# A change to a kernel

A Trainium2 kernel in Tile. Each change is traced through the code before it is run; then its result is given, and at the end why.

## The inputs

From the reference program:

~~~python
D_MODEL = 1024
BATCH = 1
SEQ = 512
DEPTH = 1
RET_HEADS = 4
RET_QK_DIM = 128
RET_V_DIM = 256
RET_CHUNK = 128
RET_QK_WIDTH = RET_HEADS * RET_QK_DIM
RET_V_WIDTH = RET_HEADS * RET_V_DIM
ROPE_BASE = 10000.0
SGU_GROUPS = 4
SGU_GROUP_DIM = 256
SGU_CHUNK = 128
SGU_WIDTH = SGU_GROUPS * SGU_GROUP_DIM
IN_WIDTHS = (RET_QK_WIDTH, RET_QK_WIDTH, RET_V_WIDTH, RET_V_WIDTH, SGU_WIDTH, SGU_WIDTH, D_MODEL, D_MODEL)
IN_WIDTH = 7168
IN_SPLITS = (512, 1024, 2048, 3072, 4096, 5120, 6144)
PEER_HEADS = 8
PEER_N_KEYS = 128
PEER_N_EXPERTS = PEER_N_KEYS * PEER_N_KEYS
PEER_KEY_DIM = 256
PEER_HALF = PEER_KEY_DIM // 2
PEER_TOPK = 16
PEER_TOKEN_BLOCK = 128
N_MOD = 6
EPS = 1e-6
kernel_name = "hybrid_retention_sgu_peer_block"
_first_inputs = setup_inputs
_narrow_inputs = setup_inputs
~~~

The reference program's inputs, by name, type and shape:

~~~text
x: float32 [1, 512, 1024]
c: float32 [1, 1024]
w_ada: float32 [1, 1024, 6144]
b_ada: float32 [1, 6144]
norm1_g: float32 [1, 1024]
w_in: float32 [1, 1024, 7168]
ret_gn_g: float32 [1, 1024]
sgu_ln_g: float32 [1, 1024]
sgu_ln_b: float32 [1, 1024]
sgu_w: float32 [1, 4, 128, 128]
sgu_b: float32 [1, 4, 128]
w_ret_out: float32 [1, 1024, 1024]
w_sgu_out: float32 [1, 1024, 1024]
w_out: float32 [1, 1024, 1024]
norm2_g: float32 [1, 1024]
peer_w_q: float32 [1, 1024, 2048]
peer_sub_keys: float32 [1, 8, 2, 128, 128]
peer_u: float32 [1, 16384, 1024]
peer_v: float32 [1, 16384, 1024]
final_g: float32 [1024]
~~~

## The kernel

This version passes the check below. Parts that the changes do not touch are left out, as marked.

~~~python
from contextlib import ExitStack
import numpy as np
import concourse.bass as bass
import concourse.tile as tile
from concourse import mybir
from concourse._compat import with_exitstack
from concourse.masks import make_identity
F32 = mybir.dt.float32
F32R = mybir.dt.float32r
F16 = mybir.dt.float16
BF16 = mybir.dt.bfloat16
I32 = mybir.dt.int32
U32 = mybir.dt.uint32
AF = mybir.ActivationFunctionType
OP = mybir.AluOpType
AX = mybir.AxisListType
S, D = 512, 1024
NT = S // 128
ND = D // 128
H = 4
PH = 8
NHP = 2 * PH
K = 16
NA = 3
TP = 128 * NA
HC = 64
TA = TP - HC
EPS = 1e-6
CAND = 16 + 7 * 8 + 8
NEG = -3.0e38
TB = 32
TO = 16
# ... lines 33 to 39 stand in the diff
        self.nc, self.pool, self.units = nc, pool, []
        self.ra, self.sa = 5, 3
        self.nd = self.ns = self.ng = 0
        self.raw, self.hl = {}, {}
        self.plain = set()
    def add(self, ap, prep=None, plain=False):
        self.units.append((ap, prep))
        if plain:
            self.plain.add(len(self.units) - 1)
    def dma(self, upto):
        while self.nd < min(upto, len(self.units)):
            t = self.pool.tile([128, 1024], F32, name="raw", tag="raw", bufs=5)
            self.nc.sync.dma_start(t, self.units[self.nd][0])
            self.raw[self.nd] = t
            self.nd += 1
    def prep(self, k):
        ap, f = self.units[k]
        if f is not None:
            f(self.raw[k])
            self.units[k] = (ap, None)
    def split(self, upto):
        while self.ns < min(upto, len(self.units)):
            k = self.ns
            self.dma(k + 1)
            if k in self.plain:
                self.ns += 1
                continue
            self.prep(k)
            r = self.raw.pop(k)
            h = self.pool.tile([128, 1024], F32R, name="wh", tag="wh", bufs=4)
            l = self.pool.tile([128, 1024], F32R, name="wl", tag="wl", bufs=4)
            self.nc.scalar.copy(h, r)
            if k + 1 in self.raw:
                self.prep(k + 1)
            self.nc.vector.tensor_tensor(l, r, h.bitcast(F32), op=OP.subtract)
            self.hl[k] = (h, l)
            self.ns += 1
    def get(self):
        k = self.ng
        self.ng += 1
        self.dma(k + self.ra)
        self.split(k + self.sa)
        self.split(k + 1)
        return self.raw.pop(k) if k in self.plain else self.hl.pop(k)
def plan():
    steps, bq, dq, pend = [], [], [], []
    t = {"P": 0.0, "V": 0.0, "n": 0, "credit": 0.0, "go": False}
    def ahead():
        while pend and pend[0][0] <= t["P"]:
            _, st, c = pend.pop(0)
            steps.append(st)
            t["P"] += c
        steps.append(("U", t["n"]))
        t["n"] += 1
        t["P"] += 4.35
        if t["go"]:
            t["credit"] += GPU
    def pump():
        while (bq or dq) and t["V"] <= t["P"] + 6.0:
            if t["credit"] >= 1.0:
                t["credit"] -= 1.0
                steps.append(("gather",))
                t["V"] += 1.3
                continue
            st, c, after = (bq or dq).pop(0)
            while len(pend) > 1:
                steps.append(pend[0][1])
# ... lines 107 to 113 stand in the diff
                pend.append((t["V"] + 1.0, after[0], after[1]))
    def score(hp):
        steps.append(("score", hp))
        t["P"] += 0.9
        dq.append((("st1", hp), 3.2, None))
        if hp % 2:
            dq.append((("st2", hp // 2), 3.4, None))
# ... lines 121 to 126 stand in the diff
    ahead()
    for g in range(4):
        for u in range(4):
            if g and u:
                score(4 * (g - 1) + u)
# ... lines 132 to 146 stand in the diff
        dq.append((("list", i, 1), 4.2 if i else 4.8, (("listT", i), 0.8)))
    dq.append((("wstart",), 0.0, None))
    for b in range(TA // TO):
        dq.append((("oh", b), 4.6, (("wmm", b), 1.8)))
    while bq or dq:
        pump()
        if bq or dq:
            ahead()
    while pend:
        ahead()
    for _ in range(t["n"] % 2):
        ahead()
    return steps, t["n"]
@with_exitstack
def block_kernel(ctx: ExitStack, tc: tile.TileContext, a, out, dbg=None):
    nc = tc.nc
    V, A, P, T = nc.vector, nc.scalar, nc.gpsimd, nc.tensor
    def pool(name, bufs=1, side=None, space=None):
        kw = {} if space is None else {"space": space}
        return tc.tile_pool(name=name, bufs=bufs, side=side, reuse_waits="tile", **kw) if space is None \
            else tc.tile_pool(name=name, bufs=bufs, **kw)
    def dump(name, ap, slot=None):
        if dbg is not None and name in dbg:
            nc.sync.dma_start(dbg[name] if slot is None else dbg[name][slot], ap)
    psum = ctx.enter_context(pool("psum", bufs=8, space=bass.MemoryType.PSUM))
    cp = ctx.enter_context(pool("cp"))
    dr = ctx.enter_context(pool("dr", space=bass.MemoryType.DRAM))
    ctx.enter_context(tc.manual_schedule())
# ... lines 175 to 177 left out
    def small(p, shape, dt=F32, tag="sm"):
# ... lines 179 to 181 left out
    def rsqrt(p, dst, src, n, mul, tag):
# ... lines 183 to 185 left out
        A.activation(w, src, AF.Sqrt, scale=mul, bias=epsb)
        V.tensor_scalar(m, src, mul, EPS, op0=OP.mult, op1=OP.add)
        V.reciprocal(r, w)
# ... lines 189 to 193 left out
        V.tensor_scalar(w, w, -0.5, 1.5, op0=OP.mult, op1=OP.add)
        V.tensor_tensor(dst, w, r, op=OP.mult)
    wt = ctx.enter_context(pool("wt"))
    big_p = ctx.enter_context(pool("big"))
    tmp2_cm = pool("tmp2"); tmp2 = tmp2_cm.__enter__()
    tmp_cm = pool("tmp"); tmp = tmp_cm.__enter__()
    def big(shape, dt, name):
        return big_p.tile(shape, dt, name=name, tag="big", bufs=6)
# ... lines 202 to 212 left out
    def ada_dma(k, where=None, eng=None):
        ada_raw[k] = []
        for h in range(2):
            t = where[:, h] if where is not None else tmp.tile([128, 4, 256], F32, name="ada", tag="ada", bufs=4)
            (eng or P).dma_start(t, a["w_ada"][k, h])
            ada_raw[k].append(t)
    def ada_acc(k):
        acc = [tmp.tile([128, 256], F32, name="acc%d" % h, tag="acc", bufs=4) for h in range(2)]
        raw = ada_raw.pop(k)
        for j in range(4):
            for h in range(2):
# ... lines 224 to 226 left out
                else:
                    V.scalar_tensor_tensor(acc[h], raw[h][:, j, :], cT[:, kc:kc + 1], acc[h], op0=OP.mult, op1=OP.add)
        V.tensor_tensor(acc[0], acc[0], acc[1], op=OP.add)
        return acc[0]
    mod = cp.tile([128, 4, 8], F32, name="mod")
    def ada_sum(acc, which, d, gcol):
# ... lines 233 to 236 left out
        V.tensor_tensor(b, ps[:, 0:2], cols[:, gcol + 1:gcol + 3, d], op=OP.add)
        V.tensor_scalar(mod[:, 2 * which + 1, d:d + 1], mod[:, 2 * which + 1, d:d + 1], 1.0, cols[:, gcol, d:d + 1],
                        op0=OP.add, op1=OP.mult)
    gates = cp.tile([128, 2, D], F32, name="gates")
    def gate_sum(acc, which, q):
# ... lines 242 to 244 left out
        V.tensor_tensor(g, ps[:, 0:256], g, op=OP.add)
    GQ, GK, GV, GG, GU, GSV, GA, GB = 0, 1, 2, 4, 6, 8, 10, 12
    ws = Stream(nc, wt)
    def add_group(w, g):
        for u in range(4):
            ws.add(w[g, u])
    def add_two(w, prep=None):
        for u in range(4):
            for g in range(2):
                ws.add(w[g, u], None if prep is None else (lambda r, g=g: prep(r, g)))
# ... lines 255 to 264 left out
    def gate_prep(r, g):
        V.tensor_tensor(r.rearrange("p (a n) -> p a n", a=2), r.rearrange("p (a n) -> p a n", a=2),
                        gates[:, 0:1, g * 512:(g + 1) * 512].to_broadcast([128, 2, 512]), op=OP.mult)
# ... lines 268 to 272 left out
    while ia < NAH or jf < NCH:
        if jf < NCH and (jf < NAH + PRE or (jf - NAH - PRE) * (NAH - 6) < ia * (NCH - NAH - PRE)):
            items.append((jf, True))
            jf += 1
        else:
            items.append((ia, False))
            ia += 1
    for st in steps:
        if st[0] == "U":
            ws.add(a["uT"][st[1]], plain=True)
        elif st[0] == "q":
            ws.add(a["w_q"][st[1], st[2]])
    for i in range(PRE):
        ws.add(a["uT"][items[i][0]])
    for i in range(NCH):
        if PRE <= i + LA < NCH and items[i + LA][1]:
            ws.add(a["uT"][items[i + LA][0]])
        ws.add(a["v"][items[i][0] * 128:(items[i][0] + 1) * 128, :])
    def unit_mm(mode, u, wH, wL, sH, sL, targets, dds=(0, 1)):
        wH = wH.rearrange("p (a n) -> p a n", a=2)
        wL = wL.rearrange("p (a n) -> p a n", a=2)
        for ps, b in targets:
            ab = slice(b * 128, (b + 1) * 128)
# ... lines 296 to 306 left out
    def gemm(mode, sH, sL, evict, hooks=None, tiles=(0, 1, 2, 3)):
        banks = {}
        for u in range(4):
            wH, wL = ws.get()
# ... lines 311 to 317 left out
    xn = big([128, NT, D], F32, "xn")
    stage = [big([128, 2, 2, 4, 256], F32, "stage") for _ in range(3)]
# ... lines 320 to 322 left out
    ws.dma(1)
    ada_dma(1, stage[0][:, 1], nc.sync)
    ws.dma(2)
    for k in range(2, 6):
        ada_dma(k, stage[k // 2][:, k % 2], nc.sync)
        if k < 5:
            ws.dma(k + 1)
# ... lines 330 to 334 left out
    for t in range(NT):
        scr = tmp2.tile([128, D], BF16, name="scr4", tag="t2", bufs=5)
        A.activation(scr, xn[:, t, :], AF.Square, accum_out=ss[:, t:t + 1])
    rsqrt(cp, rs, ss, NT, 1.0 / D, "rq")
# ... lines 339 to 343 left out
    hH = big([128, ND, S], F32R, "hH")
    hL = big([128, ND, S], F32R, "hL")
# ... lines 346 to 353 left out
    def to_hT(d, ps):
        w = tmp2.tile([128, S], F32, name="ht", tag="t2", bufs=5)
        A.activation(w, ps, AF.Identity, bias=mod[:, 0, d:d + 1], scale=mod[:, 1, d:d + 1])
        A.copy(hH[:, d, :], w)
        V.tensor_tensor(hL[:, d, :], w, hH[:, d, :].bitcast(F32), op=OP.subtract)
# ... lines 359 to 363 left out
    def warm_up(n):
        for _ in range(n):
            T.matmul(warm[:, 0:128], ones, ident, start=True, stop=True)
    warm_up(50)
    ws.ra, ws.sa = 0, 0
# ... lines 369 to 383 left out
    ws.split(1)
    st_c(0)
    ws.split(2)
    for d in range(ND):
        st_b(d + 1)
        st_a(d + 2)
        ws.split(d + 3)
        if d == 3:
            ws.dma(10)
        st_c(d + 1)
        if d == 0:
            banks0 = [(bank(), b) for b in range(4)]
            banks1 = [(bank(), b) for b in range(2)]
            ws.dma(6)
            for k in (6, 7):
                ada_dma(k, None, nc.sync)
                ws.dma(k + 1)
        if d % 2 == 0:
            wu = [ws.get(), ws.get()]
        for (wH, wL), bs in zip(wu, (banks0, banks1)):
            unit_mm("nat", d // 2, wH, wL, hH, hL, bs, dds=(d % 2,))
    lnr = big([128, 2, D], F32, "lnr")
    svg = big([128, NT, D], F32, "svg")
    nc.sync.dma_start(lnr[:, 0, :], a["ln_g"].to_broadcast([128, D]))
    nc.sync.dma_start(lnr[:, 1, :], a["ln_b"].to_broadcast([128, D]))
    nc.sync.dma_start(rope, a["rope"])
    nc.sync.dma_start(wsT, a["wsT"])
    nc.sync.dma_start(bsb, a["sgu_b"].to_broadcast([128, 512]).rearrange("p (g t) -> p g t", g=4))
    nc.sync.dma_start(gates[:, 0, :], a["b_ada"][2:3, :].to_broadcast([128, D]))
    nc.sync.dma_start(gates[:, 1, :], a["b_ada"][5:6, :].to_broadcast([128, D]))
    ws.dma(12)
    for g in range(4):
        P.affine_select(wsT[:, g, :], wsT[:, g, :], pattern=[[1, 128]], compare_op=OP.is_ge, fill=0.0,
# ... lines 417 to 419 left out
    ws.ra, ws.sa = 5, 3
# ... lines 421 to 428 left out
    def ada_bg():
        if ada_wait:
# ... lines 431 to 433 left out
            elif k < 20:
# ... lines 435 to 441 left out
        ada_wait.append((k, ada_acc(k)))
# ... lines 443 to 448 left out
    def ln_stats():
        for t in range(NT):
            st = tmp.tile([128, 2, 6], F32, name="st", tag="st", bufs=2)
# ... lines 452 to 455 left out
    def ln_apply(t):
        v = svg[:, t, :]
        V.scalar_tensor_tensor(v, v, mv[:, t, 0:1], lnr[:, 0, :], op0=OP.subtract, op1=OP.mult)
        V.scalar_tensor_tensor(v, v, lrs[:, t:t + 1], lnr[:, 1, :], op0=OP.mult, op1=OP.add)
    qk = big([128, 2, H, S], F32, "qk")
    def ev_rope(w):
        def f(b, ps):
            x = ps.rearrange("p (h d) -> p h d", h=H)
            x1, x2 = x[:, :, 0:64], x[:, :, 64:128]
            cb = rope[:, b, 0:1, :].to_broadcast([128, H, 64])
            sb = rope[:, b, 1:2, :].to_broadcast([128, H, 64])
            r = tmp2.tile([128, H, 128], F32, name="rr", tag="t2", bufs=5)
            u = tmp.tile([128, H, 64], F32, name="ru", tag="ru", bufs=2)
            V.tensor_tensor(r[:, :, 0:64], x1, cb, op=OP.mult)
            V.tensor_tensor(u, x2, sb, op=OP.mult)
            V.tensor_tensor(r[:, :, 0:64], r[:, :, 0:64], u, op=OP.subtract)
            u = tmp.tile([128, H, 64], F32, name="ru", tag="ru", bufs=2)
            V.tensor_tensor(r[:, :, 64:128], x1, sb, op=OP.mult)
            V.tensor_tensor(u, x2, cb, op=OP.mult)
            V.tensor_tensor(r[:, :, 64:128], r[:, :, 64:128], u, op=OP.add)
            pend.append((w, b, r))
        return f
    pend = []
    def rope_tr():
# ... lines 480 to 483 left out
        A.copy(qk[:, w, :, b * 128:(b + 1) * 128], ps.rearrange("p (h t) -> p h t", h=H))
    yH = yL = None
    mixed = {}
    def mix(cc):
# ... lines 488 to 492 left out
        m = tmp2.tile([128, NT, 128], F32, name="mx", tag="t2", bufs=5)
        V.tensor_tensor(m, ps.rearrange("p (n t) -> p n t", n=NT), bsb[:, g:g + 1, :].to_broadcast([128, NT, 128]),
                        op=OP.add)
        mixed[cc] = m
    def split_y(cc):
        m = mixed.pop(cc).rearrange("p n t -> p (n t)")
        A.copy(yH[:, cc, :], m)
        V.tensor_tensor(yL[:, cc, :], m, yH[:, cc, :].bitcast(F32), op=OP.subtract)
    def ev_u(g):
        def f(b, ps):
            cc = 4 * g + b
            u = tmp2.tile([128, S], F32, name="ug", tag="t2", bufs=5)
# ... lines 505 to 515 left out
    yH = big([128, ND, S], F32R, "yH")
    yL = big([128, ND, S], F32R, "yL")
# ... lines 518 to 526 left out
    brb = big([128, ND, S], F32, "brb")
# ... lines 528 to 542 left out
    def dec_load(h):
        dec[h] = tmp.tile([128, S], F32, name="dec", tag="dec", bufs=2)
        P.dma_start(dec[h], a["decay"][h])
    def scores(h):
        p = tmp.tile([128, 1024], F32, name="PT", tag="ada", bufs=4)
        p2 = tmp.tile([128, 256], F32, name="PT2", tag="pt2", bufs=3)
# ... lines 549 to 558 left out
    v = big([128, NT, D], F32, "v")
    def ev_v(g):
        def f(b, ps):
            A.copy(v[:, b, g * 512:(g + 1) * 512], ps)
        return f
    z = big([128, NT, D], F32, "z")
    hmv = cp.tile([128, NT, H, 2], F32, name="hmv")
    hrs = cp.tile([128, NT, H], F32, name="hrs")
    def pv(i, hp):
        ps = bank()
        for hh in range(2):
            h = 2 * hp + hh
# ... lines 571 to 573 left out
        A.copy(z[:, i, hp * 512:(hp + 1) * 512], ps)
        for hh in range(2):
            st = tmp.tile([128, 2, 6], F32, name="st", tag="st", bufs=2)
            V.bn_stats(st[:, 0, :], ps[:, hh * 256:(hh + 1) * 256])
            V.bn_aggr(hmv[:, i, 2 * hp + hh, :], st[:, 0, :])
# ... lines 579 to 581 left out
    def hn_apply(i):
        for h in range(H):
            zz = z[:, i, h * 256:(h + 1) * 256]
            V.tensor_scalar(zz, zz, hmv[:, i, h, 0:1], hrs[:, i, h:h + 1], op0=OP.subtract, op1=OP.mult)
# ... lines 586 to 591 left out
    def ev_g(g):
        def f(b, ps):
            s_ = tmp2.tile([128, 512], F32, name="sg", tag="t2", bufs=5)
# ... lines 595 to 598 left out
    def zT(cc):
# ... lines 600 to 604 left out
        V.scalar_tensor_tensor(zL[:, cc, :], ps, gc, zH[:, cc, :].bitcast(F32), op0=OP.mult, op1=OP.subtract)
# ... lines 606 to 614 left out
    zH = big([128, ND, S], F32R, "zH")
    zL = big([128, ND, S], F32R, "zL")
    sga = None
    def ev_ga(g):
        def f(b, ps):
            nonlocal sga
            if sga is None:
                sga = big([128, ND, S], F32, "sga")
# ... lines 623 to 628 left out
    mH = big([128, ND, S], F32R, "mH")
    mL = big([128, ND, S], F32R, "mL")
    def ev_ret(g):
        def f(b, ps):
            dm = 4 * g + b
            w = tmp2.tile([128, S], F32, name="mg", tag="t2", bufs=5)
            V.tensor_tensor(w, ps, sga[:, dm, :], op=OP.mult)
            V.tensor_tensor(w, w, brb[:, dm, :], op=OP.add)
            A.copy(mH[:, dm, :], w)
            V.tensor_tensor(mL[:, dm, :], w, mH[:, dm, :].bitcast(F32), op=OP.subtract)
# ... lines 639 to 648 left out
    kp = ctx.enter_context(pool("kp", side="right"))
    tk_cm = pool("tk", side="right"); tkp = tk_cm.__enter__()
    x2 = big([128, NT, D], F32, "x2")
    xn2 = big([128, NT, D], F32, "xn2")
    x2d = dr.tile([NT, 128, D], F32, name="x2d")
# ... lines 654 to 657 left out
    bk = [[bank() for _ in range(4)] for _ in range(2)]
    last = []
    for u in range(4):
        for g in range(2):
            if u >= 2:
                ws.sa = 0
            w = ws.get()
            if u < 2:
                unit_mm("nat", u, w[0], w[1], mH, mL, [(bk[g][b], b) for b in range(NT)])
            else:
                last.append((u, g, w))
# ... lines 669 to 671 left out
    def x2_tile(t):
        for g in range(2):
            xx = x2[:, t, g * 512:(g + 1) * 512]
            V.tensor_tensor(xx, bk[g][t], xx, op=OP.add)
        P.dma_start(x2d[t], x2[:, t, :])
        A.activation(xn2[:, t, :], x2[:, t, :], AF.Square, accum_out=ss2[:, t:t + 1])
    def xn2_tile(t):
        rsqrt(kp, rs2[:, t:t + 1], ss2[:, t:t + 1], 1, 1.0 / D, "r2")
        V.tensor_scalar(xn2[:, t, 0:512], x2[:, t, 0:512], rs2[:, t:t + 1], None, op0=OP.mult)
        A.activation(xn2[:, t, 512:1024], x2[:, t, 512:1024], AF.Copy, scale=rs2[:, t:t + 1])
    h2H = big([128, ND, S], F32R, "h2H")
    h2L = big([128, ND, S], F32R, "h2L")
    h2B = kp.tile([128, D], F32, name="h2B")
    h2d = dr.tile([HC, D], F32, name="h2d")
    def h2w(t):
        if t < NA:
            return h2F[:, :, t * 128:(t + 1) * 128]
        return x2[:, t, :].rearrange("p (d t) -> p d t", d=ND)
    def h2_tile(t):
        w = h2w(t)
        pq = []
        for q in range(2):
            ps = bank()
            pq.append(ps)
# ... lines 696 to 698 left out
        for q in range(2):
            for i in range(4):
                d = 4 * q + i
                pi = pq[q][:, i * 128:(i + 1) * 128]
                if q:
                    V.tensor_scalar(w[:, d, :], pi, mod[:, 3, d:d + 1], mod[:, 2, d:d + 1], op0=OP.mult, op1=OP.add)
                else:
                    A.activation(w[:, d, :], pi, AF.Identity, bias=mod[:, 2, d:d + 1], scale=mod[:, 3, d:d + 1])
    def h2_split(t):
        ts = slice(t * 128, (t + 1) * 128)
        w = h2w(t)
        for q in range(2):
            dq = slice(4 * q, 4 * q + 4)
            A.copy(h2H[:, dq, ts], w[:, dq, :])
            V.tensor_tensor(h2L[:, dq, ts], w[:, dq, :], h2H[:, dq, ts].bitcast(F32), op=OP.subtract)
        if t in (0, NA):
            for q in range(2):
# ... lines 716 to 718 left out
                if t:
                    A.copy(h2B[:, q * 512:(q + 1) * 512], ps)
                else:
                    hc = xn2[:HC, 0, q * 512:(q + 1) * 512]
                    A.copy(hc, ps[:HC, :])
# ... lines 724 to 727 left out
    for t in range(NA):
        x2_mm(t + 1)
        if t < NA - 1:
# ... lines 731 to 734 left out
        else:
            ws.split(ws.ng + 1)
            h2_tile(t)
            h2_split(t)
            ws.split(ws.ng + 2)
            x2_tile(t + 1)
            xn2_tile(t + 1)
    ws.sa = 3
    def chain_b():
        h2_tile(NA)
        h2_split(NA)
    sd = dr.tile([NAH // 2, 128, 2, TA], F32, name="sd")
    sp_t = [None]
    def u_mm(parts=((0, TA),)):
        h, l = ws.get()
# ... lines 750 to 752 left out
        for p, q in parts:
            for d in range(ND):
                cs = slice(HC + p, HC + q)
# ... lines 756 to 759 left out
    def ahead(c):
        r = ws.get().rearrange("p (d k) -> p d k", d=ND)
# ... lines 762 to 765 left out
        if c % 2 == 0:
            sp_t[0] = kp.tile([128, 2, TA], F32, name="spl", tag="spl", bufs=2)
# ... lines 768 to 770 left out
    keysT, qp = None, None
    MV = tkp.tile([128, NT, NHP, K], F32, name="MV")
    MI = tkp.tile([128, NT, NHP, K], U32, name="MI")
    CT = tkp.tile([128, NT, PH, K], F32, name="CT")
    CI = tkp.tile([128, NT, PH, K], U32, name="CI")
# ... lines 776 to 787 left out
    def stage1(sets):
        top16([(MV[:, t, hp, :], MI[:, t, hp, :], x, tkp.tile([128, 128], F32, name="wk", tag="wk", bufs=4))
               for t, hp, x in sets])
    def stage2(sets):
        r = []
        for t, h in sets:
            c = tkp.tile([128, CAND], F32, name="cand", tag="cand", bufs=3)
            wk = tkp.tile([128, CAND], F32, name="cwk", tag="cwk", bufs=3)
            s1, s2 = MV[:, t, 2 * h, :], MV[:, t, 2 * h + 1, :]
            V.tensor_scalar(c[:, 0:16], s2, s1[:, 0:1], None, op0=OP.add)
            V.tensor_tensor(c[:, 16:72].rearrange("p (r c) -> p r c", c=8),
                            s1[:, 1:8].rearrange("p (r o) -> p r o", o=1).to_broadcast([128, 7, 8]),
                            s2[:, 0:8].rearrange("p (o c) -> p o c", o=1).to_broadcast([128, 7, 8]), op=OP.add)
            V.tensor_scalar(c[:, 72:CAND], s1[:, 8:16], s2[:, 0:1], None, op0=OP.add)
            r.append((CT[:, t, h, :], CI[:, t, h, :], c, wk))
        top16(r)
    qn, qs, s_a = [0], {}, {}
    def q_unit(g, u):
        nonlocal qbanks
        w = ws.get()
# ... lines 808 to 810 left out
        if u == 3:
            for ps, b in qbanks:
                q = qp[:, (qn[0] % 4) * 512:(qn[0] % 4 + 1) * 512]
                qn[0] += 1
                A.copy(q, ps)
                qs[4 * g + b] = q
    qbanks = None
    def score(hp):
        q = qs.pop(hp)
        ps = bank()
        for t in range(NT):
            T.matmul(ps[:, t * 128:(t + 1) * 128], q[:, t * 128:(t + 1) * 128], keysT[:, hp, :], start=True, stop=True)
        i = hp % 15
        s = (qp[:, 2048 + i * TP:2048 + (i + 1) * TP] if i < 5 else lt[:, (i - 5) * TP:(i - 4) * TP])
        s = s.rearrange("p (t n) -> p t n", t=NA)
        A.copy(s, ps[:, :TP].rearrange("p (t n) -> p t n", t=NA))
        A.copy(s_b[:, hp, :], ps[:, TP:S])
        s_a[hp] = s
    NJ = PH * K
    IN = kp.tile([128, 128], F16, name="IN")
    P.iota(IN, pattern=[[1, 128]], base=0, channel_multiplier=0, allow_small_or_imprecise_dtypes=True)
    E_IDX = kp.tile([128, NJ], U32, name="eidx")
    gB = kp.tile([128, NJ], F32, name="gB")
    HJ = NJ // 2
# ... lines 835 to 838 left out
    def prep(tiles, g, st):
        n = len(tiles)
        t0 = tiles[0]
        w = n * NJ
        ii = qp[:, 0:w].bitcast(I32)
        pf, fi, u = (qp[:, i * st:i * st + w] for i in range(1, 4))
        ib = qp[:, 4 * st:4 * st + w].bitcast(BF16).rearrange("p (h w j) -> p h w j", w=2, j=K)
        sm = qp[:, 5 * st:5 * st + n * PH]
        def v3(x):
            return x.rearrange("p (h j) -> p h j", j=K)
        x = CT[:, t0:t0 + n].rearrange("p t h j -> p (t h) j")
        gv = v3(g)
        A.copy(pf, CI[:, t0:t0 + n].rearrange("p t h j -> p (t h j)"))
        V.tensor_tensor(gv, x, x[:, :, 0:1].to_broadcast([128, n * PH, K]), op=OP.subtract)
        A.activation(g, g, AF.Exp)
        V.tensor_scalar(ii, pf, 8.0, 8.0, op0=OP.max, op1=OP.subtract)
        V.tensor_scalar(ii, ii, 3, None, op0=OP.arith_shift_right)
        V.tensor_copy(fi, ii)
        V.tensor_scalar(u, fi, 1.0, 8.0, op0=OP.min, op1=OP.mult)
        V.scalar_tensor_tensor(pf, fi, -8.0, pf, op0=OP.mult, op1=OP.add)
        V.tensor_reduce(sm, gv, axis=AX.X, op=OP.add)
        V.tensor_tensor(pf, pf, u, op=OP.subtract)
        V.reciprocal(sm, sm)
        V.scalar_tensor_tensor(u, fi, 8.0, pf, op0=OP.is_ge, op1=OP.mult)
        V.tensor_tensor(ib[:, :, 0, :], v3(fi), v3(u), op=OP.add)
        V.tensor_tensor(ib[:, :, 1, :], v3(pf), v3(u), op=OP.subtract)
        V.tensor_tensor(gv, gv, sm.rearrange("p (h o) -> p h o", o=1).to_broadcast([128, n * PH, K]), op=OP.mult)
        return ib.rearrange("p h w j -> p (h w j)")
    def resolve_a(t, ib, lt):
        e = lt[:, 0:2048].bitcast(BF16).rearrange("p (i q) -> p i q", i=K)
        mx = lt[:, 2048:4096].bitcast(BF16)
        A.copy(mx.rearrange("p (i q j) -> p i q j", i=K, j=K),
               MI[:, t].rearrange("p q (i o) -> p i q o", o=1).to_broadcast([128, K, NHP, K]))
        for i in range(K):
            V.tensor_scalar(e[:, i, :], ib, float(i), None, op0=OP.is_equal)
    def resolve_b(lt, k1, k2):
        e = lt[:, 0:2048].bitcast(BF16).rearrange("p (i q) -> p i q", i=K)
        mx = lt[:, 2048:4096].bitcast(BF16)
        ef = e.rearrange("p i q -> p (i q)")
        V.tensor_tensor(ef, ef, mx, op=OP.mult)
        n = 2 * NJ * K // 2
        while n > 2 * NJ:
            V.tensor_tensor(ef[:, 0:n], ef[:, 0:n], ef[:, n:2 * n], op=OP.add)
            n //= 2
        ev = e.rearrange("p i (h w j) -> p i h w j", w=2, j=K)
        for w, dst in ((0, k1), (1, k2)):
            V.tensor_tensor(dst.rearrange("p (h j) -> p h j", h=PH), ev[:, 0, :, w, :], ev[:, 1, :, w, :], op=OP.add)
    gA = ibA = None
    kk = {}
    def soft():
        nonlocal gA, ibA
        gA = qp[:, 2624:2624 + NA * NJ]
        ibA = prep(range(NA), gA, 512)
    def lists(t, part):
        if part == 0:
            resolve_a(t, ibA[:, t * 2 * NJ:(t + 1) * 2 * NJ], lt)
            return
        o = 3072 + (t % 2) * 256
        kk[t] = (qp[:, o:o + 128], qp[:, o + 128:o + 256])
        resolve_b(lt, *kk[t])
        if t == 0:
            kc = lt[:HC, 0:NJ]
            ec = lt[:HC, NJ:2 * NJ].bitcast(U32)
            V.scalar_tensor_tensor(kc, kk[t][0][:HC], 128.0, kk[t][1][:HC], op0=OP.mult, op1=OP.add)
            V.tensor_copy(ec, kc)
            A.copy(EC_IDX[:HC, :], ec[:, :HJ])
            P.dma_start(EC_IDX[HC:, :], ec[:, HJ:])
            A.copy(gC[:HC, :], gA[:HC, 0:HJ])
            P.dma_start(gC[HC:, :], gA[:HC, HJ:NJ])
        dump("k1", kk[t][0], t)
        dump("k2", kk[t][1], t)
        dump("g", gA[:, t * NJ:(t + 1) * NJ], t)
    def lists_t(t):
# ... lines 912 to 915 left out
        n = 128 - f
        ts = slice(t * 128 + f - HC, (t + 1) * 128 - HC)
        o = 3584 + (t % 2) * 256
        gt = qp[:, o:o + 128]
        gh = qp[:, o + 128:o + 192].bitcast(F16)
        gl = qp[:, o + 192:o + 256].bitcast(F16)
        A.activation(gt, ps[:, 256:384], AF.Copy, scale=GSC)
        A.copy(gh, gt)
        P.tensor_tensor(gl, gt, gh, op=OP.subtract)
        def wide(x):
            return x[:, f:128].rearrange("p (t o) -> p t o", o=1).to_broadcast([128, n, 4])
        A.copy(KX[:, ts, :], wide(ps[:, 0:128]))
# ... lines 928 to 947 stand in the diff
    ohA = ohB = None
    def w_setup():
        nonlocal ohB, IX, KX, K2, GX
        ohB = big([128, 8192], F16, "ohB")
        IX = ohB[:, 4096:6144].rearrange("p (a n) -> p a n", a=32)
        KX = ohB[:, 6144:6144 + 4 * TA].rearrange("p (t f) -> p t f", f=4)
        K2 = ohB[:, 7680:7680 + TA]
        GX = kp.tile([128, 2, TA, 4], F16, name="GX")
        P.iota(IX.rearrange("p a (t f) -> p a t f", f=4), pattern=[[4, 32], [0, TO], [1, 4]], base=0,
               channel_multiplier=0, allow_small_or_imprecise_dtypes=True)
    IX = KX = K2 = None
    K2X = {}
    def k2_wide(b):
        if b < TA // TO:
            K2X[b] = wx.tile([128, TO, 128], F16, name="k2x", tag="k2x", bufs=2)
            A.copy(K2X[b], K2[:, b * TO:(b + 1) * TO].rearrange("p (t o) -> p t o", o=1).to_broadcast([128, TO, 128]))
    def onehots(b):
        ts = slice(b * TO, (b + 1) * TO)
        def bc(x):
            return x.rearrange("p (o t) f -> p o (t f)", o=1).to_broadcast([128, 32, TO * 4])
# ... lines 968 to 972 left out
        V.tensor_tensor(Al, bc(KX[:, ts, :]), IX, op=OP.is_equal)
        V.tensor_tensor(B_, K2X.pop(b), IN.rearrange("p (o n) -> p o n", o=1).to_broadcast([128, TO, 128]),
                        op=OP.is_equal)
# ... lines 976 to 978 left out
    def wmm(b):
        B_, Ah, Al = OH.pop(b)
        s, r = divmod(b * TO, TB)
        if r == 0:
            stg[s] = big([128, 128, TB], F32, "stg")
# ... lines 984 to 992 left out
        if r + TO == TB:
            P.dma_start(wd[:, :, s].rearrange("q k f t -> k q f t"), stg.pop(s).rearrange("p (q f) t -> p q f t", f=4))
    wx = None
    dots = kp.tile([128, NJ], F32, name="dots")
    dotC = kp.tile([128, HJ], F32, name="dotC")
    NGT = 2 * NJ + 2 * HJ
    def seg(i):
        if i < 2 * NJ:
            return ("u", "v")[i // NJ], i % NJ, E_IDX, (h2B, dots, gB, accB, NJ)
        i -= 2 * NJ
        return ("u", "v")[i // HJ], i % HJ, EC_IDX, (h2C, dotC, gC, accC, HJ)
    accB = accC = h2C = None
# ... lines 1005 to 1014 stand in the diff
                             in_offset=bass.IndirectOffsetOnAxis(ap=ix[:, j:j + 1], axis=0))
        gt_t[i] = r
    def consume():
        i = ng[1]
        ng[1] += 1
        r = gt_t.pop(i)
        tab, j, _, (hx, dt, gx, acc, nj) = seg(i)
        if tab == "u":
            V.scalar_tensor_tensor(r, r, 1.0, hx, op0=OP.mult, op1=OP.mult, accum_out=dt[:, j:j + 1])
            if j == nj - 1:
                A.activation(dt, dt, AF.Gelu)
                V.tensor_tensor(dt, dt, gx, op=OP.mult)
        else:
            V.scalar_tensor_tensor(acc, r, dt[:, j:j + 1], acc, op0=OP.mult, op1=OP.add)
    for st in steps:
        k = st[0]
        if k == "U":
            ahead(st[1])
        elif k == "chainB":
            chain_b()
            keysT = big([128, 2 * NHP, 128], F32, "keysT")
            P.dma_start(keysT[:, :NHP, :], a["keysT"])
# ... lines 1037 to 1043 stand in the diff
            score(st[1])
        elif k == "st1":
            s = s_a.pop(st[1])
            stage1([(t, st[1], s[:, t, :]) for t in range(NA)])
        elif k == "st2":
            stage2([(t, st[1]) for t in range(NA)])
        elif k == "soft":
            soft()
# ... lines 1052 to 1057 stand in the diff
        elif k == "bst2":
# ... lines 1059 to 1068 stand in the diff
            tk_cm.__exit__(None, None, None)
# ... lines 1070 to 1082 stand in the diff
    dump("h2B", h2B)
    dump("wd", wd)
    while ng[1] < ng[0]:
        consume()
# ... lines 1087 to 1093 stand in the diff
    h2C = mn.tile([128, D], F32, name="h2C")
    for f in (0, HC):
        nc.sync.dma_start(h2C[f:f + HC, :], h2d)
    gr = [big([128, 4, D], F32, "gr") for _ in range(2)]
    NG = 8
    wq_t, s_t, gs_t, at = {}, {}, {}, {}
    nw = {False: 0, True: 0}
    def w_load(q):
        wq_t[q] = wq_r[q[0]][:, nw[q[0]] % 2]
        nw[q[0]] += 1
        nc.sync.dma_start(wq_t[q], wd[q[1]])
    def s_load(pr):
        s_t[pr] = kp.tile([128, 2, TA], F32, name="sp2", tag="spl", bufs=2)
        nc.sync.dma_start(s_t[pr], sd[pr])
    def a_make(c, isfull, between=None):
        g = gs_t.pop(c) if isfull else s_t[c // 2][:, c % 2, :]
        w = mn.tile([128, TA], F32, name="aw", tag="aw", bufs=2)
        hl = mn.tile([128, 2 * TA + HC], F32R, name="ah", tag="ah", bufs=4)
# ... lines 1112 to 1114 left out
        A.copy(h, w)
        A.copy(hl[:, TA:TA + HC], w[:, 0:HC])
        if between is not None:
            between()
        V.tensor_tensor(l, w, h.bitcast(F32), op=OP.subtract)
        at[c] = hl
    accs = None
    def v_mm(i, tiles, vhl, hl, halves=(0, 1)):
        vh, vl = vhl
        st, sp = (i == 0), (i == NCH - 1)
        for t in tiles:
            if t == 0:
                x = hl[:, TA:TA + 128]
                runs = ((x, vh, st, False), (x, vl, False, sp))
            else:
                o = HC + (t - 1) * 128
                h, l = hl[:, o:o + 128], hl[:, TA + HC + o:TA + HC + o + 128]
                runs = ((h, vh, st, False), (h, vl, False, False), (l, vh, False, sp))
# ... lines 1133 to 1139 stand in the diff
    def gathers(n):
        cap[0] = min(cap[0] + RAMP, NG - 1)
        while ng[0] < min(NGT, ng[1] + int(cap[0])):
            gather()
        for _ in range(n):
            if ng[1] < NGT:
                consume()
                gather()
    gring = [gr[i // 4][:, i % 4, :] for i in range(NG)]
    loads = []
    seen = set()
    for i, (c, f) in enumerate(items):
        for key, fn in (() if f else ((("s", c // 2), lambda c=c: s_load(c // 2)),)) + \
                ((("w", f, c // 4), lambda c=c, f=f: w_load((f, c // 4))),):
            if key not in seen:
                seen.add(key)
                loads.append((i, fn))
    lp = [0]
    def load_upto(i):
        while lp[0] < len(loads) and loads[lp[0]][0] <= i:
            loads[lp[0]][1]()
            lp[0] += 1
    def do_u(i):
        if i < NCH and items[i][1]:
            ps = u_mm()
            g = mn.tile([128, TA], F32, name="gs", tag="gs", bufs=PRE)
            A.activation(g, ps[:, :TA], AF.Gelu)
            gs_t[items[i][0]] = g
    x3 = fo = None
    ss3 = mn.tile([128, NT], F32, name="ss3")
    ss4 = mn.tile([128, 1], F32, name="ss4")
    rs3 = mn.tile([128, NT], F32, name="rs3")
    def fin_load():
        nonlocal x3, fo
        x3 = big([128, NT, D], F32, "x3")
        fo = big([128, NT, D], F32, "fo")
# ... lines 1176 to 1183 stand in the diff
        nonlocal part
        part = gr[1][:, 0:2, :]
        P.dma_start(part[:HC, 1, :], accC[HC:, :])
    def half_a():
        for e in range(2):
            A.copy(part[:, 0, HV[e]], accs[e])
        nc.sync.dma_start(part[HC:, 1, :], part[:HC, 0, :])
        A.copy(part[:HC, 0, :], accC[:HC, :])
    def half_res():
        V.tensor_tensor(part[:, 0, :], part[:, 0, :], part[:, 1, :], op=OP.add)
        V.tensor_tensor(part[:, 0, :], part[:, 0, :], gates[:, 1, :], op=OP.mult)
        V.tensor_tensor(x3[:, 0, :], x3[:, 0, :], part[:, 0, :], op=OP.add)
# ... lines 1196 to 1202 stand in the diff
            V.tensor_tensor(x3[:, t, HV[e]], x3[:, t, HV[e]], w[e], op=OP.add)
        sq(t, slice(0, D), ss3[:, t:t + 1])
        V.tensor_tensor(fo[:, t, :], x3[:, t, :], fo[:, NA, :], op=OP.mult)
    def fin(t):
        rsqrt(mn, rs3[:, t:t + 1], ss3[:, t:t + 1], 1, 1.0 / D, "r3")
# ... lines 1208 to 1214 stand in the diff
    def fin_half(t):
        for e in range(2):
            V.tensor_tensor(fo[:, t, HV[e]], x3[:, t, HV[e]], fo[:, NA, HV[e]], op=OP.mult)
        V.tensor_tensor(ss4, ss4, ss3[:, t:t + 1], op=OP.add)
        rsqrt(mn, rs3[:, t:t + 1], ss4, 1, 1.0 / D, "r3")
        ts = slice(t * 128, (t + 1) * 128)
        V.tensor_scalar(fo[:, t, HV[0]], fo[:, t, HV[0]], rs3[:, t:t + 1], None, op0=OP.mult)
        A.activation(fo[:, t, HV[1]], fo[:, t, HV[1]], AF.Copy, scale=rs3[:, t:t + 1])
        for e in range(2):
            nc.sync.dma_start(out[ts, HV[e]], fo[:, t, HV[e]])
    def fin_b(k):
        x, w = x3[:, NA, :] if k else None, fo[:, 0, :] if k else None
        if k == 0:
            fin_load()
        elif k == 3:
            A.activation(dummy, ones[:, 0:1], AF.Sqrt)
            P.tensor_tensor(w, accB, gates[:, 1, :], op=OP.mult)
            P.tensor_tensor(x, x, w, op=OP.add)
        elif k == 5:
            sq(NA, slice(0, D), ss3[:, NA:NT])
        elif k == 6:
            rsqrt(mn, rs3[:, NA:NT], ss3[:, NA:NT], 1, 1.0 / D, "r3")
        elif k == 7:
            A.activation(x, x, AF.Copy, scale=rs3[:, NA:NT])
            P.tensor_tensor(x, x, fo[:, NA, :], op=OP.mult)
            P.dma_start(out[NA * 128:, :], x)
    for i in range(PRE):
# ... lines 1242 to 1249 left out
    left = NGT - ng[1]
    cost = [1 + (PRE <= i + LA and items[i + LA][1]) for i in range(NCH - LAST)]
    per = left / (sum(cost) - 4)
    since = 0
    assert not any(f for _, f in items[-LAST - LA:])
    for i in range(NCH - LAST):
        if i == NCH - LAST - 1:
            ws.sa = 4
        if i + LA >= PRE:
            do_u(i + LA)
        v_mm(i, range(NA), ws.get(), at.pop(items[i][0]))
# ... lines 1261 to 1268 left out
    for i in range(NCH - LAST, NCH):
        fin_l.append((i, ws.get(), at.pop(items[i][0])))
        if i == NCH - LAST:
            for t in range(NA):
# ... lines 1273 to 1278 left out
    assert since > 7 and ng[1] == NGT
    half_b()
    for t in range(NA - 1):
# ... lines 1282 to 1290 left out
    for e in range(2):
        for i, vhl, hl in fin_l:
            v_mm(i, (NA - 1,), vhl, hl, (e,))
        res_half(NA - 1, e)
    fin_half(NA - 1)
# ... lines 1296 to 1305 left out
def layout(i):
# ... lines 1307 to 1336 left out
    r["keysT"] = np.ascontiguousarray(i["peer_sub_keys"][0].reshape(16, 128, 128).transpose(2, 0, 1))
# ... lines 1338 to 1343 left out
def kernel(**inputs):
# ... lines 1345 to 1350 left out
    out = nc.dram_tensor("out_0_dram", (S, D), F32, kind="ExternalOutput").ap()
# ... lines 1352 to 1354 left out
    return r.results[0]["out_0_dram"].reshape(1, S, D)
~~~

## The check

Each version is built for the chip and then run in the instruction-level simulator with its race detector on. The run must end, and the outputs must be finite and agree with the reference within bounds. A version can fail by a data race, a semaphore race, a deadlock, NaN or inf, wrong values, a read of memory that it has not written, or a refusal by the build. The simulator fills memory that was never written with NaN and refuses most reads of bytes that still belong to an earlier tile. Tile gives a tile its slot at its first write; tiles of one tag take their slots in the order in which the code first writes them, while other ready work may be reordered; a deadlock over slots is found when the kernel is built.

## Change 1, to the kernel above

~~~diff
--- before.py
+++ after.py
@@ -33,7 +33,7 @@
 GSC = 2.0 ** 14
 GPU = 1.5
 LA = 2
-PRE = 4
+PRE = 7
 RAMP = 0.5
 class Stream:
     def __init__(self, nc, pool):
@@ -107,7 +107,7 @@
                 t["P"] = max(t["P"], pend[0][0]) + pend[0][2]
                 pend.pop(0)
             steps.append(st)
-            if st[0] == "gstart":
+            if st[0] == "blist":
                 t["go"] = True
             t["V"] = max(t["V"], t["P"] - 2.0) + c
             if after is not None:
@@ -121,6 +121,7 @@
         if hp % 4 == 3:
             bq.append((("bst1", hp // 4), 4.2, None))
             bq.append((("bst2", hp // 4), 2.4, None))
+            bq.append((("blist", hp // 4), 5.0, None))
     ahead()
     ahead()
     steps.append(("chainB",))
@@ -132,15 +133,13 @@
             steps.append(("q", g, u))
             t["P"] += 5.2
             t["V"] += 1.15
+            if t["go"]:
+                t["credit"] += 1.0
             if g and not u:
                 score(4 * (g - 1))
             pump()
     for u in range(4):
         score(12 + u)
-    bq.append((("blist", 0), 4.0, None))
-    bq.append((("blist", 1), 3.4, None))
-    bq.append((("blist", 2), 4.2, None))
-    bq.append((("gstart",), 0.0, None))
     dq.append((("soft",), 4.0, None))
     for i in range(NA):
         dq.append((("list", i, 0), 3.4, None))
@@ -928,20 +927,58 @@
         A.copy(K2[:, ts], ps[:, 128 + f:256])
         A.copy(GX[:, 0, ts, :], wide(gh))
         A.copy(GX[:, 1, ts, :], wide(gl))
-    ibB = None
-    def b_lists(part):
-        nonlocal ibB
-        kf = keysT.rearrange("p a n -> p (a n)")
-        if part == 0:
-            ibB = prep([NA], gB, 128)
-            return
-        if part == 1:
-            resolve_a(NA, ibB, kf)
-            return
-        k1, k2 = qp[:, 768:896], qp[:, 896:1024]
-        resolve_b(kf, k1, k2)
+    HB = 2
+    WB = HB * K
+    def b_lists(g):
+        hs = slice(HB * g, HB * g + HB)
+        js = slice(WB * g, WB * g + WB)
+        def tb(n, dt=F32, tag=None):
+            return tkp.tile([128, n], dt, name="b" + tag, tag="b" + tag)
+        def v3(x):
+            return x.rearrange("p (h j) -> p h j", j=K)
+        pf, fi, u, sm = tb(WB, tag="pf"), tb(WB, tag="fi"), tb(WB, tag="u"), tb(HB, tag="sm")
+        ii = tb(WB, I32, "ii")
+        ibt = tb(2 * WB, BF16, "ib")
+        ib = ibt.rearrange("p (h w j) -> p h w j", w=2, j=K)
+        e = tkp.tile([128, K, 2 * WB], BF16, name="be", tag="be")
+        mx = tkp.tile([128, K, 2 * WB], BF16, name="bmx", tag="bmx")
+        gv = v3(gB[:, js])
+        x = CT[:, NA, hs]
+        A.copy(pf, CI[:, NA, hs].rearrange("p h j -> p (h j)"))
+        A.copy(mx.rearrange("p i (q j) -> p i q j", j=K),
+               MI[:, NA, 2 * HB * g:2 * HB * (g + 1)].rearrange("p q (i o) -> p i q o", o=1).to_broadcast(
+                   [128, K, 2 * HB, K]))
+        V.tensor_tensor(gv, x, x[:, :, 0:1].to_broadcast([128, HB, K]), op=OP.subtract)
+        A.activation(gB[:, js], gB[:, js], AF.Exp)
+        V.tensor_scalar(ii, pf, 8.0, 8.0, op0=OP.max, op1=OP.subtract)
+        V.tensor_scalar(ii, ii, 3, None, op0=OP.arith_shift_right)
+        V.tensor_copy(fi, ii)
+        V.tensor_scalar(u, fi, 1.0, 8.0, op0=OP.min, op1=OP.mult)
+        V.scalar_tensor_tensor(pf, fi, -8.0, pf, op0=OP.mult, op1=OP.add)
+        V.tensor_tensor(pf, pf, u, op=OP.subtract)
+        V.scalar_tensor_tensor(u, fi, 8.0, pf, op0=OP.is_ge, op1=OP.mult)
+        V.tensor_tensor(ib[:, :, 0, :], v3(fi), v3(u), op=OP.add)
+        V.tensor_tensor(ib[:, :, 1, :], v3(pf), v3(u), op=OP.subtract)
+        V.tensor_reduce(sm, gv, axis=AX.X, op=OP.add)
+        V.reciprocal(sm, sm)
+        V.tensor_tensor(gv, gv, sm.rearrange("p (h o) -> p h o", o=1).to_broadcast([128, HB, K]), op=OP.mult)
+        V.tensor_tensor(e, ibt.rearrange("p (o q) -> p o q", o=1).to_broadcast([128, K, 2 * WB]),
+                        IN[:, 0:K].rearrange("p (i o) -> p i o", o=1).to_broadcast([128, K, 2 * WB]), op=OP.is_equal)
+        ef = e.rearrange("p i q -> p (i q)")
+        V.tensor_tensor(ef, ef, mx.rearrange("p i q -> p (i q)"), op=OP.mult)
+        n = K * WB
+        while n > 2 * WB:
+            V.tensor_tensor(ef[:, 0:n], ef[:, 0:n], ef[:, n:2 * n], op=OP.add)
+            n //= 2
+        ev = e.rearrange("p i (h w j) -> p i h w j", w=2, j=K)
+        k1, k2 = tb(WB, tag="k1"), tb(WB, tag="k2")
+        for w, dst in ((0, k1), (1, k2)):
+            V.tensor_tensor(v3(dst), ev[:, 0, :, w, :], ev[:, 1, :, w, :], op=OP.add)
         V.scalar_tensor_tensor(k1, k1, 128.0, k2, op0=OP.mult, op1=OP.add)
-        V.tensor_copy(E_IDX, k1)
+        V.tensor_copy(E_IDX[:, js], k1)
+        nb[0] += WB
+        lim[0] = nb[0]
+    nb, lim = [0], [0]
     NB = TA // TB
     wd = dr.tile([32, 128, NB, 4, TB], F32, name="wd")
     OH, stg = {}, {}
@@ -1005,10 +1042,12 @@
     gt_t, gring, ng, gi = {}, [], [0, 0], [0]
     def gather():
         i = ng[0]
+        if i >= lim[0]:
+            return
         ng[0] += 1
-        if i >= NGT:
-            return
         r = gring[gi[0] % len(gring)]
+        if isinstance(r, str):
+            r = wt.tile([128, 1024], F32R, name="g" + r, tag=r, bufs=4).bitcast(F32)
         gi[0] += 1
         tab, j, ix, _ = seg(i)
         P.indirect_dma_start(out=r, out_offset=None, in_=a[tab],
@@ -1037,7 +1076,8 @@
             s_b = keysT[:, NHP:, :]
             qp = big([128, 4096], F32, "qp")
             lt = big([128, 4096], F32, "lt")
-            w_setup()
+            gw = big([128, 4, D], F32, "gw")
+            gring = [gw[:, i, :] for i in range(4)]
         elif k == "q":
             q_unit(st[1], st[2])
         elif k == "score":
@@ -1052,6 +1092,8 @@
         elif k == "list":
             lists(st[1], st[2])
         elif k == "listT":
+            if st[1] == 0:
+                w_setup()
             lists_t(st[1])
         elif k == "bst1":
             stage1([(NA, 4 * st[1] + i, s_b[:, 4 * st[1] + i, :]) for i in range(4)])
@@ -1059,10 +1101,7 @@
             stage2([(NA, 2 * st[1]), (NA, 2 * st[1] + 1)])
         elif k == "blist":
             b_lists(st[1])
-        elif k == "gstart":
-            gw = big([128, 4, D], F32, "gw")
-            gring = [gw[:, i, :] for i in range(4)]
-            for _ in range(4):
+            while ng[0] - ng[1] < len(gring) and ng[0] < lim[0]:
                 gather()
         elif k == "wstart":
             dump("MV", MV)
@@ -1070,13 +1109,14 @@
             wx_cm = pool("wx", side="right")
             wx = wx_cm.__enter__()
             ohA = big([128, 8192], F16, "ohA")
-            gring = [wx.tile([128, D], F32, name="gw%d" % i) for i in range(3)]
+            gring = ["wh", "wl"] * 4
             k2_wide(0)
         elif k == "oh":
             onehots(st[1])
         elif k == "gather":
-            consume()
-            while ng[0] - ng[1] < len(gring):
+            if ng[1] < ng[0]:
+                consume()
+            while ng[0] - ng[1] < len(gring) and ng[0] < lim[0]:
                 gather()
         elif k == "wmm":
             wmm(st[1])
@@ -1087,7 +1127,6 @@
     wx_cm.__exit__(None, None, None)
     hf_cm.__exit__(None, None, None)
     mn = ctx.enter_context(pool("mn"))
-    tmp2 = ctx.enter_context(pool("tmp3"))
     wq_f = [big([128, 4096], F32, "wqb") for _ in range(2)]
     wq_r = {f: wq_f[f][:, :8 * TA].rearrange("p (r b f t) -> p r b f t", r=2, b=NB, f=4) for f in (False, True)}
     accB, accC = (wq_f[f][:, 8 * TA:8 * TA + D] for f in (False, True))
@@ -1133,7 +1172,7 @@
             for x, y, s0, s1 in runs:
                 for e in halves:
                     T.matmul(accs[2 * t + e], x, y[:, e * 512:(e + 1) * 512], start=s0, stop=s1)
-    V.memset(accB, 0.0)
+    lim[0] = NGT
     V.memset(accB, 0.0)
     V.memset(accC, 0.0)
     cap = [2.0]
@@ -1176,8 +1215,12 @@
         P.dma_start(x3[:, NA, :], x2d[NA])
         P.dma_start(fo[:, NA, :], a["final_g"].to_broadcast([128, D]))
     HV = [slice(0, 512), slice(512, 1024)]
+    ns = [0]
+    def scratch():
+        ns[0] += 1
+        return gr[0][:, ns[0] // 2 % 4, ns[0] % 2 * 512:ns[0] % 2 * 512 + 512]
     def sq(t, es, dst):
-        scr = tmp2.tile([128, D], BF16, name="scr4", tag="t2", bufs=5)
+        scr = scratch().bitcast(BF16)
         A.activation(scr[:, es], x3[:, t, es], AF.Square, accum_out=dst)
     part = None
     def half_b():
@@ -1196,7 +1239,7 @@
         sq(0, slice(0, D), ss3[:, 0:1])
         V.tensor_tensor(fo[:, 0, :], x3[:, 0, :], fo[:, NA, :], op=OP.mult)
     def res(t):
-        w = [tmp2.tile([128, 512], F32, name="fw", tag="t2", bufs=5) for _ in range(2)]
+        w = [scratch() for _ in range(2)]
         for e in range(2):
             V.tensor_tensor(w[e], accs[2 * t + e], gates[:, 1, HV[e]], op=OP.mult)
         for e in range(2):
@@ -1208,7 +1251,7 @@
         A.activation(fo[:, t, :], fo[:, t, :], AF.Copy, scale=rs3[:, t:t + 1])
         nc.sync.dma_start(out[t * 128:(t + 1) * 128, :], fo[:, t, :])
     def res_half(t, e):
-        w = tmp2.tile([128, 512], F32, name="fw", tag="t2", bufs=5)
+        w = scratch()
         V.tensor_tensor(w, accs[2 * t + e], gates[:, 1, HV[e]], op=OP.mult)
         V.tensor_tensor(x3[:, t, HV[e]], x3[:, t, HV[e]], w, op=OP.add)
         sq(t, HV[e], ss3[:, t:t + 1] if e == 0 else ss4)
~~~

### Trace

1. The hunks in order.
- `PRE` 4 to 7: unit order, `gs` bufs.
- `plan()`: `go` is set at the first `blist`. `blist` runs per head pair after each `bst2`. A `q` step adds credit 1.0, and `gstart` goes.
- `b_lists(g)` is rewritten on `tkp` tags `bpf`, `bfi`, `bu`, `bsm`, `bii`, `bib`, `be`, `bmx`, `bk1`, `bk2`. It fills 32 columns of `gB` and `E_IDX` and raises `lim`.
- `gather()` stops at `lim[0]`. A string ring entry makes a `wt` tile of tag `wh` or `wl`.
- `gw` (tag `big`) is made at `chainB`, and `w_setup` moves to `listT` 0.
- At `wstart` the ring is `["wh", "wl"] * 4`.
- The `gather` step is guarded.
- `tmp3` is removed, and `scratch()` hands out halves of `gr[0]`. A duplicate memset goes and `lim[0] = NGT` comes.

2. Does `b_lists` read anything unwritten? `HB=2`, `WB=32`. For g=0, heads 0..1 of `CT`/`CI` come from `bst2` 0, and `MI[:, NA, 0:4]` from `bst1` 0. `score` 3 appends both ahead of `blist` 0 in `bq`, which is FIFO. For g=3, heads 6..7 and hp 12..15 are likewise ready. `IN` is iota-filled before the loop. `be` is [16, 64]; the fold starts at n=512 and runs 512, 256, 128, stops at 64, and rows 0 and 1 are then added. This agrees with the old fold. Closed.

3. Is an index used before it is written? `lim[0]` rises to 32, 64, 96, 128 only after `V.tensor_copy(E_IDX[:, js], k1)`, and `gather` returns at `i >= lim[0]`. Tile orders the indirect read behind that tracked write. Closed.

4. The `big` slots (6). `h2H` and `h2L` are held for later `u_mm`. `keysT`, `qp`, `lt` and `gw` take the other four. `ohB` at `listT` 0 needs `keysT` finished. Its last reader is `bst1` 3, and `(bq or dq).pop(0)` drains `bq` before `soft`. `listT` 0 is emitted before `("list", 2, 1)` by `while len(pend) > 1`, so it comes before `wstart`. `ohA` can take `lt`'s slot after the lists, and `stg[0]` can take `qp`'s after `listT` 2. Closed.

5. `wh` and `wl` have 4 slots each and belong to `Stream.split`. Which stream units follow the U steps? The U units are plain. After them come `for i in range(PRE): ws.add(a["uT"][items[i][0]])`, which are not plain. With `ws.sa = 3`, `get()` calls `split(k + 3)`. At the second-last U unit (index m-2, m being the units of the steps) this is `split(m+1)`, so unit m is split there: `self.nc.scalar.copy(h, r)` needs a `wh` slot, and the subtract needs a `wl` slot. At the last U, unit m+1 is split too.

6. Are gather tiles holding those slots then? A `gather` step consumes one and refills while `ng[0] - ng[1] < 8 and ng[0] < lim[0]`. So 8 are outstanding unless 128 have been issued, and eight consecutive string entries are 4 `wh` and 4 `wl`. The count of gather steps therefore decides, and `plan()` is run by hand.

7. The three leading `ahead()` calls give P=13.05. Four q steps give P=33.85, V=4.6. In g=1 the pumps end with `bst1` 60.35, `bst2` 62.75, `blist` 0 67.75, and `go` is set. Each of the eight q steps of g=2,3 adds credit 1 and pays one gather: g=2 ends at V=91.55, P=82.65, and g=3 ends at V=116.15, P=107.05. So there are 8 gathers. Scores 12..15 take P to 110.65.

8. V work left: `bst2` 2 and `blist` 2, 7.4; bst1/bst2/blist 3, 11.6; ten `st1`, 32; six `st2`, 20.4; soft, 4; lists, 10.2+13.2; twenty `oh`, 92. The sum is 190.8. P gains 2.4+36 from pending items and 4.35 per U. V gains 1.3 per gather, 1.5 gathers per U. V keeps about 6 to 8 above P: 306.95+1.95n = 149+4.35n+7, so n is about 63. Gathers are about 94+8 = 102.

9. Does `lim` let the ring drain? `ng[1]` is about 102, so `ng[0]` is about 110, below 128. Draining below 8 would need more than 120 gather steps, 18 beyond the estimate, or about 12 more U steps; rounding in the plan is far smaller. The `gw` gathers left at `wstart` are consumed long before, since about 20 `oh` blocks with some 60 gather steps follow. So all eight outstanding tiles are in `wh` and `wl`.

10. Who frees a `wh` slot before unit m is split? Only `consume()` on Vector reads a gather tile, and the outstanding ones are consumed by `gather` steps after this U or by `while ng[1] < ng[0]: consume()` after the loop. In the written order, `split` puts its subtract on Vector ahead of those consumes. That subtract needs `h`, whose copy needs a slot, which needs a consume behind it on Vector. The Trainium skill states VectorE and ScalarE queues are strict FIFO. `tc.manual_schedule()` is entered, so the written order is the evident one; if the scheduler lifted ready consumes forward, the cycle could open, but no printed line does so. The old ring used separate `wx` tiles and shared nothing with the stream.

11. Remaining places. `scratch()` uses `gr[0]`, ring entries 0..3. `assert since > 7 and ng[1] == NGT` has all gathers consumed, and reuse is tracked by tile accesses. `sq` takes a 512-word fp32 half, as bf16 1024 elements, enough for `scr[:, es]`. The half is the same width as `w` in `res`. The removed duplicate memset leaves one `accB` memset. `gs` grows by 3*1280 = 3840 bytes while `tmp3` (five tiles of 2048 bytes) goes. The `tk` total is not formed here.

12. Weighing: the indices, the folds and the `big` slots close. The slot cycle at the last two U steps is met on the planned step order, and it is found while slots are assigned at build. The forecast is a deadlock over the `wh`/`wl` tags, with the scheduler's freedom to reorder as the remaining doubt.

Verdict before the run: it deadlocks (chance of passing: 22 in 100).

### Result

The version deadlocked.

~~~text
DeadlockException: Deadlock detected!
Tile wh_7956 (needed by I-7958, InstTensorCopy from kernel.py::71) is waiting for a slot of tag 'wh' (without tag= or offset=, a tile's tag is its name) of pool 'wt' (bufs=4); all of that tag's slots are held by gwh_7623, gwh_7687, gwh_7757, gwh_7846.
Tile raw_8087 (needed by I-8088, InstDMACopy from kernel.py::52) is waiting for a slot of tag 'raw' (without tag= or offset=, a tile's tag is its name) of pool 'wt' (bufs=5); all of that tag's slots are held by raw_7832, raw_7900, raw_7954, raw_8012, raw_8054.
If the tiles on a line above must be live at the same time, raise bufs= for their tag or give some of them another tag.
  line 1395, in kernel: with tile.TileContext(nc) as tc:
~~~

## Trying a fix

Steps 5, 6 and 10 found it: `wh_7956`, needed by `I-7958`, is the look-ahead split's tile, and `gwh_7623`, `gwh_7687`, `gwh_7757`, `gwh_7846` hold the four slots. `raw_8087` waits in turn. No split may start until the ring is drained.

~~~diff
--- before.py
+++ after.py
@@ -1111,4 +1111,5 @@
             ohA = big([128, 8192], F16, "ohA")
             gring = ["wh", "wl"] * 4
+            ws.sa = 0
             k2_wide(0)
         elif k == "oh":
@@ -1125,4 +1126,5 @@
     while ng[1] < ng[0]:
         consume()
+    ws.sa = 3
     wx_cm.__exit__(None, None, None)
     hf_cm.__exit__(None, None, None)
~~~

From `wstart` on only plain units are fetched, so with `ws.sa` at 0 no `wh` or `wl` is asked for by the stream before the last `consume()`. The five `raw` slots hold units k to k+4, and the next load takes the slot of the last U unit. Three splits then follow the drain. What remains is a fault hidden so far: `PRE` at 7 alters the unit order, and the `scratch()` halves have not been run. Chance of passing: 73 in 100.

The patched version passed the check.

The run confirms that the deadlock is gone and that the rest passes, `PRE` at 7 and the `scratch()` halves included; the patched version was not run on a chip. The patch cures the fault for the check, keeps the ring of eight, and gives up the two splits ahead of the drain. "No split may start until the ring is drained" is too strong: a shorter `gring` that left slots free for the two early splits could be another cure; it was not run.

## Why change 1 failed

The rule, from the message: a tile waits while all slots of its tag are held. A slot comes free only after its holder's last use, so a last use written behind instructions of its own engine that wait for the slot, or for what is to be written into it, cannot free it in the written order.

Before the change the ring was three tiles of pool `wx`, made at `wstart`. Gathers and the stream then shared no tag, and the lookahead could split early whatever the gathers held.

On a chip. The build stops while the instructions are being ordered, so no program exists and nothing reaches a chip.

The trace in hindsight. The forecast was right. Steps 5, 6 and 10 decided it. The result settles step 9's doubt whether the ring stays full, and step 10's whether reordering frees a slot. Step 7's V was too low, since it skipped `max(t["V"], t["P"] - 2.0)`: "`bst1` 60.35" is 60.45, "V=91.55" is 91.65, "V=116.15" is 116.25. Step 9's "some 60 gather steps" after `wstart` is about 35: 92 + 1.95n = 36 + 4.35n gives n near 23. Neither changes the finding. Step 11's claim that all gathers are consumed before `scratch()` rests partly on left-out lines, because `fin_b(5)` also calls `sq`; the patched version passed with those lines as they are.

To carry over. When a change lets a second user take tiles of a tag that a prefetching stream already uses, add up both users' live tiles wherever the lookahead takes tiles of that tag, and check whether the releases are written behind the stream's own instructions.
